# A change to a kernel

A Trainium2 kernel in raw Bass. Each change is traced through the code before it is run; then its result is given, and at the end why.

## The inputs

From the reference program:

~~~python
D_MODEL = 1024
BATCH = 1
SEQ = 256
DEPTH = 1
CHUNK = 64
MEM_LEN = 256
CONV_DIM = D_MODEL
CONV_WIDTH = 3
SB_HEADS = 16
SB_HEAD_DIM = 64
SB_DIM = SB_HEADS * SB_HEAD_DIM
SB_BLOCK = 128
X_HEADS = 4
X_HEAD_DIM = 256
X_DIM = X_HEADS * X_HEAD_DIM
N_BRANCH = 3
D_FF = 4 * D_MODEL
EPS = 1e-6
IN_SPLITS = [CONV_DIM, CONV_DIM, CONV_DIM, SB_DIM, SB_DIM, SB_DIM, X_DIM, N_BRANCH * D_MODEL]
IN_COLS = int(sum(IN_SPLITS))
DEPTH_2 = 2
FOX_HEADS = 8
FOX_HEAD_DIM = 64
FOX_WIDTH = FOX_HEADS * FOX_HEAD_DIM
RET_HEADS = 4
RET_HEAD_DIM = 128
RET_WIDTH = RET_HEADS * RET_HEAD_DIM
MIX_WIDTH = FOX_WIDTH + RET_WIDTH
IN_COLS_2 = 3 * FOX_WIDTH + FOX_HEADS + 4 * RET_WIDTH
D_FF_2 = 4 * D_MODEL
Q_BLOCK = 128
RET_CHUNK = 128
ROPE_BASE = 10000.0
LN_EPS = 1e-5
GN_EPS = 1e-5
DEEPNORM_ALPHA = (2 * DEPTH_2) ** 0.25
DEEPNORM_BETA = (8 * DEPTH_2) ** -0.25
_drawn_inputs = setup_inputs
def setup_inputs(seed=0):
    out = dict(first_inputs(seed))
    for name, value in second_inputs(seed + 1).items():
        if name != "x":
            out[name + "_2"] = value
    return out
def setup_inputs(seed=0):
    import zlib
    import numpy as np
    out = dict(_drawn_inputs(seed))
    spreads = {}
    factors = {'g_mix': 2.689,
     'g_mem': 8.0,
     'q_norm_g': 8.0,
     'k_norm_g': 8.0,
     'g_mlp': 3.034,
     'ret_gn_g_2': 8.0}
    for name, (base, spread) in spreads.items():
        noise = np.random.default_rng([zlib.crc32(name.encode()), seed]).standard_normal(out[name].shape)
        drawn = base * np.exp(spread * noise) if base else spread * noise
        out[name] = __import__('jax').numpy.asarray(drawn.astype(out[name].dtype))
    for name, factor in factors.items():
        out[name] = (out[name] * factor).astype(out[name].dtype)
    return out
~~~

## The kernel

This version passes the check below. Parts that the changes do not touch are left out, as marked.

~~~python
import numpy as np
import concourse.bass as bass
from concourse import mybir
from contextlib import ExitStack
F32 = mybir.dt.float32
F32R = mybir.dt.float32r
ALU = mybir.AluOpType
ACT = mybir.ActivationFunctionType
AX = mybir.AxisListType
P = 128
D = 1024
T = 256
KT = D // P
# ... lines 14 to 22 left out
SB0 = 10
# ... lines 24 to 28 left out
EVACS1, EVACS2 = 60, 12
FOX_HEADS, RET_HEADS = 8, 4
SB_PAIRS, X_HEADS = 8, 4
G_MIX, G_MEM, G_Q, G_K, CONVW = 0, 8, 16, 18, 20
# ... lines 33 to 39 stand in the diff
        self.eng, self.sem, self.base, self.n = eng, sem, base, 0
    def mark(self, ins):
        ins.then_inc(self.sem, 1)
        self.n += 1
    def settle(self):
        self.eng.wait_ge(self.sem, self.base + self.n)
def build(nc, mem_t, x_t, x, w1, w2, rows1, rows2, rows3, par1, par2, con1, con2, turns, out):
    with ExitStack() as ctx:
        def sb(name, shape, dt=F32):
            return ctx.enter_context(nc.sbuf_tensor(name, shape, dt))
        def sem(name):
            return ctx.enter_context(nc.semaphore(name))
# ... lines 52 to 59 left out
        B5, B6, B7 = (sb(f"B{i}", [P, KT, T]) for i in (5, 6, 7))
        spb = sb("spb", [P, 2, 2, 384])
        soft = sb("soft", [P, 2, 384])
        staged = sb("staged", [P, 2, 512])
        sqh = sb("sqh", [P, 2, 512])
        rs = sb("rs", [P, 3, T])
        cst = sb("cst", [P, CONSTS1])
        par = sb("par", [P, PARAMS1])
# ... lines 68 to 77 stand in the diff
        u, y = B4, B5
        kx, qx = B6, B7
        vx = B4[:, :, :].rearrange("p a t -> p (a t)")[:, 0:2 * D].rearrange("p (m n) -> p m n", m=2)
        ox = B3
# ... lines 82 to 91 left out
        hid_s = spb[:, :, :, :].rearrange("p a b t -> p (a b t)")[:, 0:1024].rearrange(
# ... lines 93 to 100 left out
        rott = soft[:, :, :].rearrange("p a t -> p (a t)")[:, 0:512].rearrange("p (h d j) -> p h d j", h=4, d=2)
# ... lines 102 to 107 left out
        con = B7[:, :, :].rearrange("p a t -> p (a t)")[:, 0:CONSTS2]
        cos_b = con[:, C_COS:C_COS + 128].rearrange("p (m j) -> p m j", m=2)
        sin_b = con[:, C_SIN:C_SIN + 256].rearrange("p (m d j) -> p m d j", m=2, d=2)
        decay = con[:, C_DECAY:C_DECAY + 4 * T].rearrange("p (h n) -> p h n", h=4)
        causal = con[:, C_CAUSAL:C_CAUSAL + 384]
        gate_rows = soft[0:FOX_HEADS, 0, 0:T]
# ... lines 114 to 119 stand in the diff
        aps = ctx.enter_context(nc.psum_tensor("aps", [P, 4, 512], F32))
        raw_loaded = [sem("raw_loaded0"), sem("raw_loaded1")]
        x_piece = [sem(f"x_piece{i}") for i in range(4)]
        w_piece = [sem(f"w_piece{i}") for i in range(8)]
        names = """qk_scaled front_g front_hi front_lo vs_var vs_log vs_scale mem_loaded x_loaded par_loaded cst_loaded con_loaded lpar_loaded out_stored
            hi_ready lo_ready gemm_done evac act_step dve_step pads
            nsq nsum nvar nlog nrow nt nhi nlo resid acc_ready sqsum rows_loaded gn_row_loaded
# ... lines 127 to 133 stand in the diff
            wf_hi_ready wf_lo_ready f_mm f_gate
            f_sp f_decay f_out f_in0 f_in1 fx_s fx_l fx_max fx_e fx_p fx_t fx_pt fx_o fx_ohi fx_oe
            rt_x rt_tr rt_c rg_sig rg_t rn_s rn_m rn_o gn_v gn_log gn_r gn_n gn_y gn_tr gn_hi gn_lo""".split()
# ... lines 137 to 142 left out
        def heads_bank(n, j):
            return aps[:, j if n < 3 else 2 + j, :]
        def acc(m, cp):
            return aps[:, 2 * m + cp, :]
# ... lines 147 to 150 left out
        def turned(m, j):
            return aps[:, 2 * m + j, :]
# ... lines 153 to 164 left out
        def retention_bank(h):
            return (aps[:, 0, :], aps[:, 1, :], gps[:, 1, :], gps[:, 3, :])[h]
        def retention_out(b):
            return (aps[:, 1, :], aps[:, 0, :])[b]
        def retention_turned(m):
            return aps[:, 2 + m, :]
        def rotated(u):
            return aps[:, 3 if u == 3 else 2, :]
        def blocks(cols):
            return [cols[:, t:t + 3:2].unsqueeze(2) for t in range(2)]
# ... lines 175 to 177 left out
        def _(sp):
# ... lines 179 to 189 left out
            sp.dma_start(cst[:, :], con1).then_inc(s["cst_loaded"], 16)
# ... lines 191 to 194 left out
            sp.dma_start(B7[:, :, :], mem_t.rearrange("(k p) t -> p k t", p=P)).then_inc(s["mem_loaded"], 16)
# ... lines 196 to 200 left out
            sp.wait_ge(s["sb_z"], SB_PAIRS)
# ... lines 202 to 209 left out
            sp.dma_start(g_mlp, rows1[0:1, :].to_broadcast([P, D])).then_inc(s["rows_loaded"], 16)
# ... lines 211 to 214 left out
            for ly in range(LAYERS):
# ... lines 216 to 226 left out
                sp.dma_start(gn_row, rows3[ly:ly + 1, :].to_broadcast([P, 4 * P])).then_inc(s["gn_row_loaded"], 16)
# ... lines 228 to 253 left out
        def _(act):
# ... lines 255 to 261 left out
            def split_gates(n):
                act.wait_ge(s["lpar_loaded"], 16 * (n + 1))
                act.activation(wf_hi[:, :], lpar[:, W_F:PARAMS2], ACT.Copy).then_inc(s["wf_hi_ready"], 1)
# ... lines 265 to 268 left out
            def evac(dst, src, done, scale=1.0):
                act.wait_ge(s["gemm_done"], done)
                act.activation(dst, src, ACT.Copy, scale=scale).then_inc(s["evac"], 1)
            def rsqrt_start(v, tmp, r0, done):
                st.mark(act.activation(tmp, v, ACT.Ln))
                st.settle()
                act.activation(r0, tmp, ACT.Exp, scale=-0.5).then_inc(done, 1)
            def squares(src, sq, q0, q1, done):
                act.activation(sq[:, 2 * q0:2 * q1, 0:T], src[:, 2 * q0:2 * q1, :], ACT.Square)\
                   .then_inc(done, 1)
# ... lines 279 to 335 left out
            def up_hi(n, ub, m):
                act.wait_ge(s["up_tr"], 2 * n + m + 1)
                act.activation(Q_hi[:, 0:4, m * P:(m + 1) * P], four(up_bank(0, m)), ACT.Copy)\
# ... lines 339 to 365 left out
                    split(h0, l0 + 33)
                    split_gates(n)
            def sb_out(i):
# ... lines 369 to 387 stand in the diff
                    for a in range(2):
                        c = 2 * m + a
                        ins = act.activation(B7[:, 4 + c, :], heads[:, m, a * T:(a + 1) * T], ACT.Square,
# ... lines 391 to 395 left out
            def cx_out(h):
                act.wait_ge(s["cx_o"], h + 1)
                act.activation(ox[:, 2 * h:2 * h + 2, :], two(aps[:, 2, :]), ACT.Copy)\
                   .then_inc(s["cx_oe"], 1)
            def cx_copy(h):
# ... lines 401 to 403 left out
                act.activation(xpt, aps[:, 3, :], ACT.Copy).then_inc(s["cx_pt"], 1)
            def cx_exp(h):
# ... lines 406 to 408 left out
                for t in range(2):
                    act.activation(xp[:, t, :], aps[:, h % 2, t * T:(t + 1) * T], ACT.Exp,
                                   bias=small[:, 1, 2 * h + t:2 * h + t + 1], scale=1.0 / 16,
                                   accum_out=small[:, 2, 2 * h + t:2 * h + t + 1]).then_inc(s["cx_exp"], 1)
            act.preload_act_table_set("natural_log_exp_and_others")
            def front_piece(k):
# ... lines 415 to 417 left out
                act.activation(Q_hi[:, k, :], B6[:, k, :], ACT.Identity, scale=par[:, G_MIX + k:G_MIX + k + 1])\
                   .then_inc(s["front_g"], 1)
                act.wait_ge(w_piece[k], 16)
                act.activation(w_hi[:, k // 4, c], raw[:, k // 4, c], ACT.Copy)\
                   .then_inc(s["hi_ready" if k % 4 == 3 else "front_hi"], 1)
            def values_out(j):
                for m in range(2):
                    act.wait_ge(s["gemm_done"], 2 * j + 2)
                    act.activation(chunk(vs, m, j), bank(2 * j + m), ACT.Identity,
                                   scale=small[:, 3, 2 + m:3 + m]).then_inc(s["evac"], 1)
# ... lines 428 to 449 left out
            for h in range(SQK, FFN1):
# ... lines 451 to 454 left out
                elif h < CC:
                    i = (h - SQK) // 2
                    if h % 2 == 0:
                        evac(qs[:, 2 * i:2 * i + 2, :], two(ps), h + 1, scale=0.125)
                    else:
                        evac(ks[:, 2 * i:2 * i + 2, :], two(ps), h + 1)
                elif h < CH:
                    i = h - CC
                    evac(u[:, 2 * i:2 * i + 2, 2:T + 2], two(ps), h + 1)
                elif h < MK:
# ... lines 465 to 468 left out
                elif h < MV or XQ <= h < XQ + 4:
# ... lines 470 to 475 left out
                elif h < XQ:
# ... lines 477 to 479 left out
                elif h < WO1:
# ... lines 481 to 485 left out
                    elif (h - 36) % 4 == 3:
# ... lines 487 to 490 left out
                elif h == WO1:
                    act.preload_act_table_set("natural_log_exp_and_others")
                if h in (GATED["conv"] + 4, WO1):
                    for m in range(2):
                        j = int(h == WO1)
                        act.wait_ge(s["mg_tr"], 2 * j + m + 1)
                        act.activation(operand(Q_hi, m, j), four(turned(m, j)), ACT.Copy)\
                           .then_inc(s["mg_hi"], 1)
                if h == MEM0:
                    act.wait_ge(s["mem_loaded"], 16)
                    for a in range(2):
# ... lines 502 to 515 stand in the diff
                    rms_hi(1, h - MEM0 - 2, B5, R_hi)
                if h in heads_ends:
                    head_log(heads_ends.index(h))
                if CV0 <= h < CV0 + 4:
# ... lines 520 to 522 left out
                    act.activation(R_hi[:, 2 * i:2 * i + 2, :], y[:, 2 * i:2 * i + 2, :], ACT.Copy)\
# ... lines 524 to 533 left out
                if h == GATED["x"] - 1:
                    act.wait_ge(s["gemm_done"], h + 1)
                    act.wait_ge(s["cx_oe"], X_HEADS)
                    for i in range(4):
                        act.activation(Q_hi[:, 2 * i:2 * i + 2, :], ox[:, 2 * i:2 * i + 2, :], ACT.Copy)\
# ... lines 539 to 546 left out
            for ly in range(LAYERS):
# ... lines 548 to 550 left out
                def fox_softplus():
                    act.wait_ge(s["f_gate"], ly + 1)
                    st.mark(act.activation(gate_tmp, gate_rows, ACT.Abs))
                    st.settle()
                    st.mark(act.activation(gate_tmp, gate_tmp, ACT.Exp, scale=-1.0))
                    st.settle()
                    act.activation(gate_tmp, gate_tmp, ACT.Ln, bias=one_col[0:FOX_HEADS, :]).then_inc(s["f_sp"], 1)
                def fox_out(c):
                    act.wait_ge(s["fx_o"], ly * 4 + c + 1)
                    act.activation(Q_hi[:, c, :], gps[:, 3, 0:T], ACT.Copy).then_inc(s["fx_ohi"], 1)
                def fox_copy(c):
                    act.wait_ge(s["fx_t"], ly * 4 + c + 1)
                    act.activation(fpt, aps[:, 2:4, 0:384], ACT.Copy).then_inc(s["fx_pt"], 1)
                def fox_exp(c):
                    act.wait_ge(s["fx_max"], ly * 4 + c + 1)
                    for hh in range(2):
                        for t, (c0, c1) in enumerate(((0, 128), (128, 384))):
                            i = 4 * c + 2 * hh + t
                            act.activation(fl[:, hh, c0:c1], fl[:, hh, c0:c1], ACT.Exp,
                                           bias=small[:, 1, i:i + 1], accum_out=small[:, 2, i:i + 1])\
                               .then_inc(s["fx_e"], 1)
                act.preload_act_table_set("natural_log_exp_and_others")
                def rotated_out(r):
                    act.wait_ge(s["rt_tr"], ly * 4 + r + 1)
                    act.activation((rq if r < 2 else rk)[:, :, (r % 2) * P:(r % 2 + 1) * P],
                                   four(rotated(r)), ACT.Copy).then_inc(s["rt_c"], 1)
                for l in range(LWO):
                    ps = bank(l + 2)
                    done = h0 + (l + 1)
# ... lines 580 to 588 left out
                    elif l == LRG + 1:
                        for m in range(2):
                            act.wait_ge(s["gemm_done"], done)
# ... lines 592 to 595 left out
                    if l == LFV + 1:
                        act.wait_ge(s["f_mm"], ly + 1)
                        act.activation(gate_rows, gps[0:FOX_HEADS, 3, 0:T], ACT.Identity,
                                       bias=lpar[0:FOX_HEADS, B_F:B_F + 1]).then_inc(s["f_gate"], 1)
# ... lines 600 to 615 left out
                for m in range(2):
# ... lines 617 to 620 left out
                    act.activation(gs[:, 36:40], gs[:, 52:56], ACT.Exp, scale=-0.5).then_inc(s["gn_log"], 1)
                for m in range(2):
                    gs = gn_stats[:, m, :]
                    act.wait_ge(s["gn_r"], ly * 2 + m + 1)
                    for h in range(RET_HEADS):
                        c = slice(h * P, (h + 1) * P)
                        ins = act.activation(ro[:, m, c], retention_out(m)[:, c], ACT.Identity,
                                             scale=gs[:, 44 + h:45 + h], bias=gs[:, 48 + h:49 + h])
# ... lines 629 to 643 left out
        def _(dve):
# ... lines 645 to 656 left out
            def newton(v, r0, a, r, done):
# ... lines 658 to 665 left out
                else:
                    ins.then_inc(done, 1)
# ... lines 668 to 716 left out
            def mlp_norm(last):
# ... lines 718 to 720 left out
                def rooted(m):
                    dve.wait_ge(s["t_sq"], 2 * m + 2)
                    st.settle()
                    dve.tensor_scalar(stats[:, m, 14:15], stats[:, m, 20:21], stats[:, m, 21:22],
                                      EPS_RMS, ALU.add, ALU.add).then_inc(s["t_var"], 1)
# ... lines 726 to 743 left out
            def layer_norm(n, out, hi, lo, last, amid=None):
# ... lines 745 to 756 left out
                def finished(m, j):
                    t = chunk(X, m, j)
                    dve.scalar_tensor_tensor(t, t, stats[:, m, 17:18], b_row[:, 512 * j:512 * (j + 1)],
                                             ALU.mult, ALU.add).then_inc(s["t_z"], 1)
# ... lines 761 to 788 left out
            def up(uu, par_, a):
                t0 = 4 * par_ + 2 * a
                dve.wait_ge(s["ffn_relu"], uu + 1)
                dve.tensor_tensor(hid_s[:, a, :], staged[:, a, :], staged[:, a, :], ALU.mult)\
# ... lines 793 to 795 left out
                dve.tensor_tensor(Q_lo[:, t0:t0 + 2, :], two(hid_s[:, a, :]),
                                  Q_hi[:, t0:t0 + 2, :].bitcast(F32), ALU.subtract)\
                   .then_inc(s["hidden"], 1)
            def up_square(ub, m):
                dve.wait_ge(s["ffn_relu"], ub + m + 1)
                dve.tensor_tensor(hid_s[:, m, :], staged[:, m, :], staged[:, m, :], ALU.mult)\
                   .then_inc(s["ffn_sq"], 1)
            def up_lo(ub, m):
                dve.wait_ge(s["ffn_hi"], ub + m + 1)
                t = Q_lo[:, 0:4, m * P:(m + 1) * P]
                dve.tensor_tensor(t, four(up_bank(0, m)),
                                  Q_hi[:, 0:4, m * P:(m + 1) * P].bitcast(F32), ALU.subtract)\
                   .then_inc(s["hidden"], 1)
            def ffn(h0, l0, n):
# ... lines 810 to 830 left out
                    up(ub + (14 + a), 1, a)
                    split(h0, l0 + 30 + a)
                if n < LAYERS:
# ... lines 834 to 866 stand in the diff
            def head_scale(n):
                dve.wait_ge(s["hd_var"], n + 1)
                dve.wait_ge(s["hd_log"], n + 1)
                newton(hd_v, hd_r0, hd_a, hd_r, s["hd_r"])
                dve.wait_ge(s["hd_r"], n + 1)
                for m in range(2):
                    for a in range(2):
                        c = 2 * m + a
                        t = heads[:, m, a * T:(a + 1) * T]
                        ins = dve.tensor_scalar(t, t, hd_r[:, c:c + 1], None, ALU.mult)
                ins.then_inc(s["hd_z"], 1)
            def head_gain(n):
# ... lines 879 to 882 left out
                for j in range(2):
                    dve.tensor_scalar(dst[:, 2 * p:2 * p + 2, j, :], two(heads_bank(n, j)),
                                      par[:, g + j:g + j + 1], None, ALU.mult).then_inc(s["hd_out"], 1)
            def cx_max(h):
                dve.wait_ge(s["cx_s"], h + 1)
                st.mark(dve.tensor_reduce(small[:, 0, 2 * h:2 * h + 2], two(aps[:, h % 2, :]),
                                          AX.X, ALU.max))
                st.settle()
                dve.tensor_scalar(small[:, 1, 2 * h:2 * h + 2], small[:, 0, 2 * h:2 * h + 2],
                                  -1.0 / 16, None, ALU.mult).then_inc(s["cx_max"], 1)
            def cx_scale(h):
                dve.wait_ge(s["cx_exp"], 2 * h + 2)
                st.mark(dve.reciprocal(small[:, 3, 2 * h:2 * h + 2], small[:, 2, 2 * h:2 * h + 2]))
                st.settle()
                for t in range(2):
                    ins = dve.tensor_scalar(xp[:, t, :], xp[:, t, :],
                                            small[:, 3, 2 * h + t:2 * h + t + 1], None, ALU.mult)
                ins.then_inc(s["cx_p"], 1)
            def front_piece(k):
                c = slice(k % 4 * 512, k % 4 * 512 + 512)
                dve.wait_ge(s["front_g"], k + 1)
                dve.scalar_tensor_tensor(Q_lo[:, k, :], B6[:, k, :], par[:, G_MIX + k:G_MIX + k + 1],
                                         Q_hi[:, k, :].bitcast(F32), ALU.mult, ALU.subtract)
# ... lines 906 to 909 left out
                dve.tensor_tensor(w_lo[:, k // 4, c], raw[:, k // 4, c], w_hi[:, k // 4, c].bitcast(F32),
                                  ALU.subtract).then_inc(s["lo_ready" if k % 4 == 3 else "front_lo"], 1)
# ... lines 912 to 919 left out
            dve.tensor_scalar(small[:, 0, 0:2], aps[:, 2, 0:2], 1.0 / D, EPS_RMS, ALU.mult, ALU.add)\
# ... lines 921 to 925 left out
            def scaled_half(i):
# ... lines 927 to 929 left out
                dve.scalar_tensor_tensor(dst[:, 0:2, :], two(gps[:, h % 3, :]), factor, rows(2, 2),
                                         ALU.mult, ALU.mult).then_inc(s["qk_scaled"], 1)
# ... lines 932 to 945 left out
            rms_lo(0, 3, B4, H_hi, H_lo)
            split(0, 7)
            dve.wait_ge(s["nlo"], 4)
# ... lines 949 to 964 stand in the diff
                    sg = two(staged[:, staged_n % 2, :])
                    staged_n += 1
                    if h < CB:
                        t = u[:, 2 * i:2 * i + 2, 2:T + 2]
                        dve.wait_ge(s["pads"], 1)
                        dve.tensor_tensor(t, t, sg, ALU.mult).then_inc(s["staged_free"], 1)
                        dve.wait_ge(s["staged_free"], staged_n)
                        for tap in (2, 1, 0):
                            for k in (2 * i, 2 * i + 1):
                                wc = par[:, CONVW + 8 * tap + k:CONVW + 8 * tap + k + 1]
                                if tap == 2:
                                    ins = dve.tensor_scalar(y[:, k, :], u[:, k, 2:T + 2], wc, None, ALU.mult)
                                else:
                                    ins = dve.scalar_tensor_tensor(y[:, k, :], u[:, k, tap:T + tap], wc,
                                                                   y[:, k, :], ALU.mult, ALU.add)
                            st.mark(ins)
                            st.settle()
                    else:
                        t = y[:, 2 * i:2 * i + 2, :]
                        dve.tensor_tensor(t, t, sg, ALU.mult).then_inc(s["staged_free"], 1)
                elif 36 <= h < WO1 and (h - 36) % 4 == 3:
                    for m in range(2):
# ... lines 987 to 990 left out
                        if h < GATED["x"]:
                            dve.tensor_tensor(t, sg, gg, ALU.mult).then_inc(s["staged_free"], 1)
                        else:
                            st.mark(dve.tensor_tensor(sg, sg, gg, ALU.mult))
                            st.settle()
                            dve.tensor_tensor(t, t, sg, ALU.add).then_inc(s["staged_free"], 1)
# ... lines 997 to 999 left out
                if h in (GATED["conv"] + 4, WO1):
                    for m in range(2):
                        j = int(h == WO1)
                        dve.wait_ge(s["mg_hi"], 2 * j + m + 1)
                        dve.tensor_tensor(operand(Q_lo, m, j), four(turned(m, j)),
                                          operand(Q_hi, m, j).bitcast(F32), ALU.subtract)\
# ... lines 1006 to 1011 left out
                if MEM0 + 2 <= h < MEM0 + 6:
                    q = h - MEM0 - 2
                    rms_tile(q, B7, B5, g_mem)
# ... lines 1015 to 1061 left out
            for ly in range(LAYERS):
# ... lines 1063 to 1066 left out
                def fox_decays():
# ... lines 1068 to 1070 left out
                    dve.tensor_tensor_scan(decays, one_col[0:FOX_HEADS, :].to_broadcast([FOX_HEADS, T]),
                                           gate_tmp, 0.0, ALU.mult, ALU.subtract).then_inc(s["f_decay"], 1)
                def fox_max(c):
# ... lines 1074 to 1087 left out
                    dve.tensor_tensor(diagonal, diagonal, block_mask, ALU.add).then_inc(s["fx_l"], 1)
# ... lines 1089 to 1095 left out
                def fox_scale(c):
# ... lines 1097 to 1102 left out
                    dve.tensor_tensor(fl[:, :, 128:384], fl[:, :, 128:384], second.to_broadcast([P, 2, T]),
                                      ALU.mult).then_inc(s["fx_p"], 1)
                def fox_out(c):
                    dve.wait_ge(s["fx_ohi"], ly * 4 + (c + 1))
                    dve.tensor_tensor(Q_lo[:, c, :], gps[:, 3, 0:T], Q_hi[:, c, :].bitcast(F32),
                                      ALU.subtract).then_inc(s["fx_oe"], 1)
                def rotate(u):
# ... lines 1110 to 1120 left out
                    dve.tensor_tensor(x, x, rott, ALU.add).then_inc(s["rt_x"], 1)
# ... lines 1122 to 1160 left out
                def gn_moments(m):
# ... lines 1162 to 1171 left out
                    dve.tensor_scalar(gs[:, 32:36], gs[:, 25:32:2], EPS_GN, None, ALU.add).then_inc(s["gn_v"], 1)
# ... lines 1173 to 1179 left out
                def gn_gated(m):
                    dve.wait_ge(s["gn_n"], ly * 2 + m + 1)
                    dve.tensor_tensor(ro[:, m, :], ro[:, m, :], rg[:, m, :], ALU.mult).then_inc(s["gn_y"], 1)
                def gn_lo(m):
                    dve.wait_ge(s["gn_hi"], ly * 2 + m + 1)
                    dve.tensor_tensor(operand(Q_lo, m, 1), four(retention_turned(m)),
                                      operand(Q_hi, m, 1).bitcast(F32), ALU.subtract).then_inc(s["gn_lo"], 1)
# ... lines 1187 to 1205 left out
        def _(pool):
            for ly in range(LAYERS):
# ... lines 1208 to 1210 left out
                pool.dma_start(B6[:, 0:4, :], turns[ly:ly + 1, 0:4, :].to_broadcast([P, 4, T])).then_inc(s["f_in0"], 16)
                pool.dma_start(B6[:, 4:8, :], turns[ly:ly + 1, 4:8, :].to_broadcast([P, 4, T])).then_inc(s["f_in1"], 16)
        @block.tensor
        def _(pe):
# ... lines 1215 to 1276 left out
            def turn_merged(j, m):
                pe.wait_ge(s["mg"], 2 * j + m + 1)
                for k in range(4):
                    ins = pe.transpose(turned(m, j)[:, k * P:(k + 1) * P],
                                       chunk(merged, m, j)[:, k * P:(k + 1) * P], ident)
# ... lines 1282 to 1293 left out
            def sum_tiles(src, tiles, out, start, stop):
                for k in tiles:
                    ins = pe.matmul(out, ones, src[:, k, 0:T], start=(start and k == tiles[0]),
                                    stop=(stop and k == tiles[-1]))
                return ins
            def ffn(h0, l0, n, src, ready, count, after):
# ... lines 1300 to 1322 left out
                for m in range(2):
                    pe.wait_ge(s["ffn_sq"], ub + m + 1)
                    for k in range(4):
                        ins = pe.transpose(up_bank(0, m)[:, k * P:(k + 1) * P],
                                           hid_s[:, m, k * P:(k + 1) * P], ident)
# ... lines 1328 to 1333 left out
                    down(hf, l0 + 8, 1, uf + 4)
                    up(hf, l0 + 10, 1, uf + 3)
                    down(hf, l0 + 12, 0, uf + 6)
# ... lines 1337 to 1365 stand in the diff
                                    start=False, stop=True)
                ins.then_inc(s["sb_o"], 1)
# ... lines 1368 to 1374 stand in the diff
                    for a in range(2):
                        for m in range(2):
                            c = a * T + m * P
                            ins = pe.transpose(heads_bank(n, j)[:, c:c + P],
                                               heads[:, m, a * T + j * P:a * T + (j + 1) * P], ident)
                ins.then_inc(s["hd_tr"], 1)
            def cx_scores(h):
# ... lines 1382 to 1384 left out
                for t in range(2):
                    for j in range(2):
                        ins = pe.matmul(aps[:, h % 2, t * T:(t + 1) * T],
# ... lines 1388 to 1390 left out
            def cx_transpose(h):
# ... lines 1392 to 1396 left out
                for m in range(2):
                    for t in range(2):
                        ins = pe.transpose(aps[:, 3, m * T + t * P:m * T + (t + 1) * P],
                                           xp[:, t, m * P:(m + 1) * P], ident)
                ins.then_inc(s["cx_t"], 1)
            def cx_values(h):
# ... lines 1403 to 1405 left out
                for j in range(2):
                    for m in range(2):
                        c = h * 256 + j * P
                        ins = pe.matmul(aps[:, 2, j * T:(j + 1) * T], vx[:, m, c:c + P],
# ... lines 1410 to 1428 left out
            for m in range(2):
                for j in range(2):
                    pe.matmul(aps[:, 2, m:m + 1], B5[:, j, m * P:(m + 1) * P], one_col,
                              start=(m == 0 and j == 0), stop=(j == 1), skip_group_check=True)
            sum_tiles(B5, (0, 1), aps[:, 3, 0:T], True, True).then_inc(s["nsum"], 1)
            for h in range(2, FFN1):
# ... lines 1435 to 1449 left out
                elif h < XQ + 4:
                    g = (h - XQ) % 2
                    tokens_half(0, h, g, ((h - g) % 3, (h - g + 1) % 3), H_hi, H_lo, h - 1 if g == 0 else None)
                elif h < WO1:
# ... lines 1454 to 1458 left out
                    elif h < GATED["conv"]:
                        if h == GATED["sb"] + 2:
                            pe.wait_ge(s["sb_olo"], SB_PAIRS)
# ... lines 1462 to 1473 left out
                elif h < WO1 + 2:
# ... lines 1475 to 1483 left out
                elif h == WO1 + 2:
# ... lines 1485 to 1491 left out
                if h == MEM0 + 2:
                    pe.wait_ge(s["nrow"], 1)
                    pe.wait_ge(s["sqsum"], 2)
                    sum_tiles(B5, (0, 1), aps[:, 3, 0:T], True, True).then_inc(s["nsum"], 1)
                if SB0 <= h <= SB0 + 18 and h % 2 == 0:
                    t = (h - SB0) // 2
                    if t >= 2:
                        sb_values(t - 2)
                    if t < SB_PAIRS:
                        if t % 2 == 0:
                            pe.wait_ge(s["evac"], SQK + t + 2)
# ... lines 1503 to 1510 stand in the diff
                if x0 + 2 <= h < x0 + 2 + X_HEADS:
                    cx_values(h - x0 - 2)
                if x0 + 1 <= h < x0 + 1 + X_HEADS:
# ... lines 1514 to 1519 left out
            for ly in range(LAYERS):
# ... lines 1521 to 1524 left out
                def fox_scores(c):
                    if c >= 1:
                        pe.wait_ge(s["fx_l"], ly * 4 + c)
                    for hh in range(2):
                        q, k = (b[64 * hh:64 * hh + 64, c, :] for b in (fq, fk))
                        pe.matmul(aps[:, hh, 0:128], q[:, 0:128], k[:, 0:128], start=True, stop=False,
                                  skip_group_check=True)
                        ins = pe.matmul(aps[:, hh, 128:384], q[:, 128:256], k, start=False, stop=True,
                                        skip_group_check=True)
                    ins.then_inc(s["fx_s"], 1)
                def fox_transpose(c):
# ... lines 1536 to 1539 left out
                    for hh in range(2):
                        for j in range(3):
                            ins = pe.transpose(aps[:, 2 + hh, j * P:(j + 1) * P],
                                               fl[:, hh, j * P:(j + 1) * P], ident)
                    ins.then_inc(s["fx_t"], 1)
                def fox_values(c):
# ... lines 1546 to 1548 left out
                    for hh in range(2):
                        d = 64 * (2 * c + hh)
                        o = gps[64 * hh:64 * hh + 64, 3, :]
                        pt = fpt[:, hh, :]
# ... lines 1553 to 1556 left out
                def turn_rotated(u):
                    pe.wait_ge(s["rt_x"], ly * 4 + u + 1)
                    for h in range(RET_HEADS):
                        c = slice(h * P, (h + 1) * P)
                        ins = pe.transpose(rotated(u)[:, c], turning[:, u, c], ident)
                    ins.then_inc(s["rt_tr"], 1)
                def retention_values(m):
                    o = retention_out(m)
                    for h in range(RET_HEADS):
# ... lines 1566 to 1568 left out
                        if m == 1:
                            ins = pe.matmul(o[:, c], inner[:, h, 256:384], rv[:, 1, c], start=False, stop=True,
                                            skip_group_check=True)
# ... lines 1572 to 1611 left out
                for l in range(LWO):
# ... lines 1613 to 1622 left out
                    elif l == LFV + 1:
# ... lines 1624 to 1631 left out
                    elif l in (LFQ, LFK, LFQ2, LFK2):
                        rows_first(g0, p + l, b, H_hi, H_lo)
                    elif l == LRV:
                        tokens_half(g0, p + l, 0, (b, (b + 1) % 3), H_hi, H_lo, ly * 2 + 1, "rg_t")
                    elif l % 2 == 0:
# ... lines 1637 to 1667 left out
                ffn(g0, p + LFFN, ly + 1, X, s["t_z"], 4 * (1 + 2 * ly),
                    (N_LN + 2 * ly + 1, 0, X, s["t_z"], 4 * (2 + 2 * ly)) if ly + 1 < LAYERS else None)
def shape_constants():
# ... lines 1671 to 1680 stand in the diff
    ang = np.arange(T, dtype=np.float32).reshape(2, P, 1) * inv
    cos, sin = np.cos(ang).transpose(1, 0, 2), np.sin(ang).transpose(1, 0, 2)
    c2[:, C_COS:C_COS + P] = cos.reshape(P, -1)
    c2[:, C_SIN:C_SIN + 2 * P] = np.stack([-sin, sin], axis=2).reshape(P, -1)
    log_g = np.log(1.0 - 2.0 ** (-5.0 - np.arange(RET_HEADS)))
    diff = np.arange(T)[None, :] - i[:, None]
    for h in range(RET_HEADS):
        c2[:, C_DECAY + h * T:C_DECAY + (h + 1) * T] = np.where(
            diff >= 0, np.exp(log_g[h] * np.maximum(diff, 0)) * P ** -0.5, 0.0)
    block = np.where(i[None, :] <= i[:, None], 0.0, -3.0e38)
    c2[:, C_CAUSAL:C_CAUSAL + P] = block
    c2[:, C_CAUSAL + 2 * P:C_CAUSAL + 3 * P] = block
    return c1, c2
def kernel(**inputs):
    import concourse.bacc as bacc
    from concourse.bass_utils import run_bass_kernel_spmd as run
    a = {k: np.ascontiguousarray(v) for k, v in inputs.items()}
# ... lines 1698 to 1703 left out
    def value_halves(w):
        return np.concatenate([deep_halves(w[:, c:c + 512]) for c in range(0, w.shape[1], 512)])
# ... lines 1706 to 1716 left out
    w1 = np.concatenate(
        [value_halves(win[:, 5 * D:6 * D]), np.stack([sq, sk], axis=1).reshape(-1, P, HALF), c_c, c_h, c_b, value_halves(kv[:, :D]),
# ... lines 1719 to 1723 left out
    for ly in range(LAYERS):
        w = a["w_in_2"][ly]
        fq, fk = halves(w[:, 0:512]), halves(w[:, 512:1024])
        w2.append(np.concatenate(
# ... lines 1728 to 1731 left out
    w2 = np.concatenate(w2)
    def cols(v):
        return v.reshape(-1, P).T
    par1 = np.concatenate([cols(a[n]) for n in ("g_mix", "g_mem", "q_norm_g", "k_norm_g")]
# ... lines 1736 to 1754 left out
~~~

## The check

Each version is built for the chip and then run in the instruction-level simulator with its race detector on. The run must end, and the outputs must be finite and agree with the reference within bounds. A version can fail by a data race, a semaphore race, a deadlock, NaN or inf, wrong values, a read of memory that it has not written, or a refusal by the build. The simulator fills memory that was never written with NaN and refuses most reads of bytes that still belong to an earlier tile.

## Change 1, to the kernel above

~~~diff
--- before.py
+++ after.py
@@ -33,7 +33,7 @@
 PARAMS1 = 44
 B_F, W_F, PARAMS2 = 0, 1, 65
 N_MLP, N_END, N_LN = 0, 1, 2
-C_ID, C_GT, C_LE, C_ONE, C_PAST, CONSTS1 = 0, 128, 256, 384, 512, 640
+C_ID, C_PAST, C_KEEP, C_ONE, CONSTS1 = 0, 128, 256, 384, 640
 C_COS, C_SIN, C_DECAY, C_CAUSAL, CONSTS2 = 0, 128, 384, 1408, 1792
 class Steps:
     def __init__(self, eng, sem, base=0):
@@ -68,10 +68,9 @@
         lpar = sb("lpar", [P, PARAMS2])
         wf_hi, wf_lo = sb("wf_hi", [P, PARAMS2 - W_F], F32R), sb("wf_lo", [P, PARAMS2 - W_F], F32R)
         small = sb("small", [P, 4, 16])
-        ident, gt = cst[:, C_ID:C_ID + P], cst[:, C_GT:C_GT + P]
-        le_one = cst[:, C_LE:C_LE + 2 * P]
-        le, ones = cst[:, C_LE:C_LE + P], cst[:, C_ONE:C_ONE + P]
+        ident, ones = cst[:, C_ID:C_ID + P], cst[:, C_ONE:C_ONE + P]
         past = cst[:, C_PAST:C_PAST + P]
+        keep = cst[:, C_KEEP:C_KEEP + 384]
         one_col = cst[:, C_ONE:C_ONE + 1]
         qs, ks = B1, B2
         vs = B3[:, :, :].rearrange("p a t -> p (a t)").rearrange("p (m n) -> p m n", m=2)
@@ -114,6 +113,7 @@
         gate_tmp = soft[0:FOX_HEADS, 1, 0:T]
         decays = rs[:, :, :].rearrange("p a t -> p (a t)")[0:FOX_HEADS, 256:512]
         bias = B6[:, :, :].rearrange("p h (t k) -> p h t k", t=2)
+        sb_pt = B7[:, 0:3, :].rearrange("p a t -> p (a t)").rearrange("p (h n) -> p h n", h=2)
         fl = spb[:, 0, :, :]
         fpt = spb[:, 1, :, :]
         gps = ctx.enter_context(nc.psum_tensor("gps", [P, 4, 512], F32))
@@ -127,7 +127,7 @@
             t_sq t_var t_log t_z t_tr
             up_tr
             staged_free conv_y cv_hi cv_lo
-            sb_z sb_sp sb_soft sb_lb sb_t sb_arg sb_e sb_a sb_o sb_ohi sb_olo
+            sb_z sb_past sb_full sb_sp sb_sum sb_suffix sb_arg sb_e sb_t sb_pt sb_o sb_ohi sb_olo
             hd_sq hd_var hd_log hd_r hd_z hd_tr hd_out
             cx_s cx_max cx_exp cx_p cx_t cx_pt cx_o cx_oe ox_hi ox_lo
             mg mg_tr mg_hi mg_lo ffn_relu ffn_sq ffn_hi hidden
@@ -369,19 +369,28 @@
                 act.wait_ge(s["sb_o"], i + 1)
                 act.activation(Q_hi[:, i, :], gps[:, 3, 0:T], ACT.Copy).then_inc(s["sb_ohi"], 1)
             def sb_softplus(i):
+                b = spb[:, i % 2, :, :]
                 act.wait_ge(s["sb_z"], i + 1)
                 if i >= 2:
-                    act.wait_ge(s["sb_o"], i - 1)
-                b = spb[:, i % 2, :, :]
-                st.mark(act.activation(b, aps[:, 0:2, 0:384], ACT.Abs))
+                    act.wait_ge(s["sb_t"], i - 1)
+                act.activation(b[:, :, 128:256], aps[:, 0:2, 128:256], ACT.Copy).then_inc(s["sb_full"], 1)
+                act.wait_ge(s["sb_past"], i + 1)
+                if i >= 1:
+                    act.wait_ge(s["sb_arg"], i)
+                st.mark(act.activation(soft[:, :, :], b, ACT.Abs))
                 st.settle()
-                st.mark(act.activation(b, b, ACT.Exp, scale=-1.0))
+                st.mark(act.activation(soft[:, :, :], soft[:, :, :], ACT.Exp, scale=-1.0))
                 st.settle()
-                act.activation(b, b, ACT.Ln, bias=one_col).then_inc(s["sb_sp"], 1)
+                act.activation(soft[:, :, :], soft[:, :, :], ACT.Ln, bias=one_col).then_inc(s["sb_sp"], 1)
             def sb_exp(i):
                 act.wait_ge(s["sb_arg"], i + 1)
                 b = spb[:, i % 2, :, :]
                 act.activation(b, b, ACT.Exp).then_inc(s["sb_e"], 1)
+            def sb_copy(i):
+                act.wait_ge(s["sb_t"], i + 1)
+                if i >= 1:
+                    act.wait_ge(s["sb_o"], i)
+                act.activation(sb_pt, aps[:, 2:4, 0:384], ACT.Copy).then_inc(s["sb_pt"], 1)
             def head_squares(n):
                 act.wait_ge(s["evac"], heads_ends[n] + 1)
                 for m in range(2):
@@ -502,14 +511,19 @@
                         squares(B7, B5, 2 * a, 2 * a + 2, s["nsq"])
                 if h == MEM0 + 2:
                     rms_start(1)
-                if SB0 <= h <= SB0 + 18 and h % 2 == 0:
+                if SB0 <= h <= SB0 + 18:
                     t = (h - SB0) // 2
-                    if t >= 2:
-                        sb_out(t - 2)
-                    if t < SB_PAIRS:
-                        sb_softplus(t)
-                    if 1 <= t <= SB_PAIRS:
-                        sb_exp(t - 1)
+                    if h % 2 == 0:
+                        if t >= 2:
+                            sb_out(t - 2)
+                        if t < SB_PAIRS:
+                            sb_softplus(t)
+                    elif t < SB_PAIRS:
+                        if t >= 1:
+                            sb_copy(t - 1)
+                        sb_exp(t)
+                    else:
+                        sb_copy(t - 1)
                 if h + 4 < FFN1 + 2:
                     split(0, h + 4)
                 if MEM0 + 2 <= h < MEM0 + 6:
@@ -834,33 +848,31 @@
                     split(h0, l0 + 32)
                     split(h0, l0 + 33)
                     split_gates(n)
-            diag2 = past.unsqueeze(1).to_broadcast([P, 2, P])
-            def mask_diagonals(b, done):
-                for hh in range(2):
-                    t = b[:, hh, :].rearrange("p (c n) -> p c n", c=3)[:, 0:3:2, :]
-                    ins = dve.tensor_tensor(t, t, diag2, ALU.mult)
-                ins.then_inc(done, 1)
             def sb_out(i):
                 dve.wait_ge(s["sb_ohi"], i + 1)
                 dve.tensor_tensor(Q_lo[:, i, :], gps[:, 3, 0:T], Q_hi[:, i, :].bitcast(F32),
                                   ALU.subtract).then_inc(s["sb_olo"], 1)
-            def sb_parts(i):
-                b, z = spb[:, i % 2, :, :], aps[:, 0:2, 0:384]
-                dve.wait_ge(s["sb_sp"], i + 1)
-                if i >= 1:
-                    dve.wait_ge(s["sb_t"], i)
-                st.mark(dve.scalar_tensor_tensor(soft[:, :, :], z, 0.0, b, ALU.max, ALU.add))
-                st.settle()
-                mask_diagonals(soft, s["sb_soft"])
-                dve.scalar_tensor_tensor(b, z, 0.0, b, ALU.min, ALU.subtract).then_inc(s["sb_lb"], 1)
+            def sb_masked(i):
+                b = spb[:, i % 2, :, :].rearrange("p h (c n) -> p h c n", c=3)
+                z = aps[:, 0:2, 0:384].rearrange("p h (c n) -> p h c n", c=3)
+                dve.wait_ge(s["sb_full"], i + 1)
+                if i >= 2:
+                    dve.wait_ge(s["sb_t"], i - 1)
+                dve.tensor_tensor(b[:, :, 0:3:2, :], z[:, :, 0:3:2, :],
+                                  past.unsqueeze(1).unsqueeze(1).to_broadcast([P, 2, 2, P]), ALU.add)\
+                   .then_inc(s["sb_past"], 1)
             def sb_arg(i):
                 b = spb[:, i % 2, :, :]
-                dve.wait_ge(s["sb_t"], i + 1)
-                dve.wait_ge(s["sb_lb"], i + 1)
-                dve.tensor_tensor(b, b, aps[:, 2:4, 0:384], ALU.subtract).then_inc(s["sb_arg"], 1)
-            def sb_mask(i):
-                dve.wait_ge(s["sb_e"], i + 1)
-                mask_diagonals(spb[:, i % 2, :, :], s["sb_a"])
+                dve.wait_ge(s["sb_sp"], i + 1)
+                dve.scalar_tensor_tensor(soft[:, :, :], b, 0.0, soft[:, :, :], ALU.max, ALU.add)\
+                   .then_inc(s["sb_sum"], 1)
+                dve.wait_ge(s["sb_sum"], i + 1)
+                for hh in range(2):
+                    ins = dve.tensor_tensor_scan(soft[:, hh, ::-1], keep[:, ::-1], soft[:, hh, ::-1], 0.0,
+                                                 ALU.mult, ALU.add)
+                ins.then_inc(s["sb_suffix"], 1)
+                dve.wait_ge(s["sb_suffix"], i + 1)
+                dve.tensor_tensor(b, b, soft[:, :, :], ALU.subtract).then_inc(s["sb_arg"], 1)
             def head_var(n):
                 dve.wait_ge(s["hd_sq"], n + 1)
                 dve.tensor_scalar(hd_v, hd_sum, 1.0 / 256, EPS_RMS, ALU.mult, ALU.add).then_inc(s["hd_var"], 1)
@@ -949,16 +961,15 @@
             dve.memset(u[:, :, 0:2], 0.0).then_inc(s["pads"], 1)
             staged_n = 0
             for h in range(SQK, FFN1):
-                if SB0 <= h <= SB0 + 18 and h % 2 == 0:
+                if SB0 <= h <= SB0 + 18:
                     t = (h - SB0) // 2
-                    if t >= 2:
-                        sb_out(t - 2)
-                    if 1 <= t <= SB_PAIRS:
-                        sb_arg(t - 1)
-                    if t < SB_PAIRS:
-                        sb_parts(t)
-                    if 1 <= t <= SB_PAIRS:
-                        sb_mask(t - 1)
+                    if h % 2 == 0:
+                        if t >= 2:
+                            sb_out(t - 2)
+                        if t < SB_PAIRS:
+                            sb_masked(t)
+                    elif t < SB_PAIRS:
+                        sb_arg(t)
                 if CH <= h < MK:
                     dve.wait_ge(s["evac"], h + 1)
                     i = (h - CH) % 4
@@ -1337,29 +1348,30 @@
                 last_down(l0 + 30, 1, ub + 16)
             def sb_scores(i):
                 if i >= 1:
-                    pe.wait_ge(s["sb_lb"], i)
+                    pe.wait_ge(s["sb_past"], i)
                 for hh in range(2):
                     q, k = qs[64 * hh:64 * hh + 64, i, :], ks[64 * hh:64 * hh + 64, i, :]
-                    pe.matmul(aps[:, hh, 0:256], k[:, 0:128], q, start=True, stop=True)
-                    ins = pe.matmul(aps[:, hh, 256:384], k[:, 128:256], q[:, 128:256],
-                                    start=True, stop=True)
+                    pe.matmul(aps[:, hh, 0:128], q[:, 0:128], k[:, 0:128], start=True, stop=False,
+                              skip_group_check=True)
+                    ins = pe.matmul(aps[:, hh, 128:384], q[:, 128:256], k, start=False, stop=True,
+                                    skip_group_check=True)
                 ins.then_inc(s["sb_z"], 1)
-            def sb_between(i):
-                pe.wait_ge(s["sb_soft"], i + 1)
+            def sb_transpose(i):
+                pe.wait_ge(s["sb_e"], i + 1)
                 if i >= 1:
-                    pe.wait_ge(s["sb_arg"], i)
+                    pe.wait_ge(s["sb_pt"], i)
                 for hh in range(2):
-                    pe.matmul(aps[:, 2 + hh, 0:384], gt, soft[:, hh, :], start=True, stop=False)
-                    ins = pe.matmul(aps[:, 2 + hh, 128:256], ones, soft[:, hh, 256:384],
-                                    start=False, stop=True)
+                    for j in range(3):
+                        ins = pe.transpose(aps[:, 2 + hh, j * P:(j + 1) * P],
+                                           spb[:, i % 2, hh, j * P:(j + 1) * P], ident)
                 ins.then_inc(s["sb_t"], 1)
             def sb_values(i):
-                pe.wait_ge(s["sb_a"], i + 1)
+                pe.wait_ge(s["sb_pt"], i + 1)
                 if i >= 1:
                     pe.wait_ge(s["sb_olo"], i)
                 for hh in range(2):
                     c = (2 * i + hh) * 64
-                    a = spb[:, i % 2, hh, :]
+                    a = sb_pt[:, hh, :]
                     out = gps[64 * hh:64 * hh + 64, 3, :]
                     pe.matmul(out[:, 0:256], vs[:, 0, c:c + 64], a[:, 0:256], start=True, stop=False)
                     ins = pe.matmul(out[:, 128:256], vs[:, 1, c:c + 64], a[:, 256:384],
@@ -1368,7 +1380,7 @@
             def turn_heads(n):
                 pe.wait_ge(s["hd_z"], n + 1)
                 if n == 0:
-                    pe.wait_ge(s["sb_lb"], SB_PAIRS)
+                    pe.wait_ge(s["sb_past"], SB_PAIRS)
                 else:
                     pe.wait_ge(s["hd_out"], 2 * n)
                 for j in range(2):
@@ -1503,8 +1515,8 @@
                         if t == 0:
                             pe.wait_ge(s["nrow"], 2)
                         sb_scores(t)
-                    if 1 <= t <= SB_PAIRS:
-                        sb_between(t - 1)
+                if SB0 + 3 <= h <= SB0 + 17 and h % 2:
+                    sb_transpose((h - SB0 - 3) // 2)
                 if h - 2 in heads_ends:
                     turn_heads(heads_ends.index(h - 2))
                 x0 = X0
@@ -1671,10 +1683,9 @@
     i = np.arange(P)
     c1 = np.zeros((P, CONSTS1), np.float32)
     c1[:, C_ID:C_ID + P] = np.eye(P)
-    c1[:, C_GT:C_GT + P] = i[:, None] > i[None, :]
-    c1[:, C_LE:C_LE + P] = i[:, None] <= i[None, :]
-    c1[:, C_ONE:C_ONE + P] = 1.0
-    c1[:, C_PAST:C_PAST + P] = i[:, None] < i[None, :]
+    c1[:, C_PAST:C_PAST + P] = np.where(i[None, :] < i[:, None], 0.0, -3.0e38)
+    c1[:, C_KEEP:C_KEEP + 384] = 1.0
+    c1[:, C_KEEP + 127:C_KEEP + 384:256] = 0.0
     c2 = np.zeros((P, CONSTS2), np.float32)
     half = P // 2
     inv = np.float32(10000.0) ** (-np.arange(half, dtype=np.float32) / np.float32(half))
~~~

### Trace

1. The hunks in order.
- Constants: `C_KEEP` covers 256:640, `C_ONE` 384:512; `CONSTS1` stays 640.
- Views: `gt`, `le`, `le_one` go; `keep` is new.
- `sb_pt`: a `[P, 2, 384]` view of `B7[:, 0:3, :]`.
- Semaphores: one more by count.
- ACT `sb_softplus` reworked, `sb_copy` new; the schedule now uses odd `h`.
- DVE `sb_masked` and a new `sb_arg`; `sb_parts`, `sb_mask` go; new schedule.
- PE `sb_scores` with queries on partitions, `sb_transpose` into `aps` banks 2 and 3, `sb_values` reading `sb_pt`.
- `turn_heads(0)` waits on `sb_past`; PE schedule.
- Host: additive mask `past`, and `keep`.

2. Constants. `C_KEEP + 127:C_KEEP + 384:256` gives columns 383 and 639, which are `keep[127]` and `keep[383]`. Are `ones` and `one_col` still ones? Columns 384:512 lie in the 1.0 fill and contain neither zero. Columns 0:640 are all written on the host and loaded under `cst_loaded`. Any use of `le` or `le_one` outside the printed lines cannot be checked here.

3. Scores. Bank `hh` receives query block 0 against keys 0:128 in columns 0:128 with `start=True`, then query block 1 against keys 0:256 in columns 128:384 with `start=False`. The Trainium skill, "PSUM — Partial Sum Buffer", states that a first matmul clears the written bits of the whole bank on the quadrants it writes, and that a later matmul overwrites where a bit is clear. The first output spans 128 partitions, so columns 128:384 are overwritten, not added to.

4. Mask and weights. Blocks 0 and 2 are the diagonals, taken by `0:3:2`; `past[p, j]` is 0 for j < p, the strict past. For a masked entry b ≈ -3e38: Abs 3e38, Exp 0, Ln(1) = 0, max(b, 0) + 0 = 0. The final b − suffix stays finite and Exp gives 0. Row 0 of block 0 is all zero weights, with no division.

The reversed scan computes state = keep·state + soft from column 383 down. At 383 the state is 0; at 127 keep is 0, so query block 1's sum does not leak into block 0. Each column holds the inclusive suffix sum of softplus. The old argument was log σ(z) − exclusive suffix = z − softplus(z) − exclusive suffix, which equals z − inclusive suffix. The formulas agree.

5. Transposes. Column block j of `spb` goes to block j of bank 2 + hh: [keys 0, queries 0], [keys 0, queries 1], [keys 1, queries 1]. `sb_values` reads `a[:, 0:256]` with `vs[:, 0]` and `a[:, 256:384]` with `vs[:, 1]` into `out[:, 128:256]`, matching that layout.

6. Operands. `sb_masked` has one PSUM input, one SBUF broadcast, three free dims. The scan's inputs are both SBUF from partition 0, with step −1; whether a scan accepts a negative step, the Trainium skill does not say, so this stays open. `sb_copy` reads two PSUM banks on ACT, which has PSUM access.

7. Schedule. h = 10: PE scores(0), ACT softplus(0), DVE masked(0). h = 11: DVE arg(0), ACT exp(0). h = 13: PE transpose(0), ACT copy(0), exp(1). h = 14: values(0), out(0). h = 27: transpose(7), copy(7) through the `else` branch (t = 8). h = 28: values(7), out(7). Every stage runs 8 times. Within a step the chain z → full → past → sp → arg → e → t → pt → o → ohi → olo points forward in each queue. softplus(2) at h = 14 needs `sb_t` ≥ 1, from h = 13. copy(1) at h = 15 needs `sb_o` ≥ 1, from h = 14. No cycle appears among these waits.

8. Banks 0, 1, `spb` and `soft`.
- ACT's copy finishes before DVE reads the bank (`sb_full`); scores(i+1) waits `sb_past` ≥ i+1, which covers both readers.
- `spb` slot reuse waits `sb_t` ≥ i − 1, the transpose of i − 2, on both engines.
- Abs into `soft` waits `sb_arg` ≥ i, the last DVE read, and `sb_past`, which follows `sb_full`.
- The DVE chain is fenced by `sb_sum` and `sb_suffix`.
- `turn_heads(0)` writes banks 0 and 1 after `sb_past` ≥ 8.
These are ordered.

9. transpose(0) at h = 13 follows the `sum_tiles` into `aps[:, 3, 0:T]` only if `MEM0 + 2` ≤ 12. `MEM0` is not printed. The `t == 0` wait `pe.wait_ge(s["nrow"], 2)` at h = 10 needs the second `nsum`, which PE issues at h = `MEM0 + 2`, earlier in the same loop body. So `MEM0 + 2` ≤ 10, and bank 3's norm readers finish before scores(0). Later transposes wait `sb_pt` ≥ i. The last reader, copy(7), is waited for by values(7) at h = 28.

10. `sb_pt` is bytes of `B7` tiles 0 to 2. Who else touches them?
- The memory load and `squares(B7, B5, ...)` at `MEM0`; these precede `nsum` and so `nrow` ≥ 2.
- DVE `rms_tile(q, B7, B5, g_mem)` for h in `MEM0 + 2` to `MEM0 + 5`, at most h = 13. Tiles 0 to 2 fall to q = 0 and 1 if each q takes two of eight tiles, at h ≤ 11. With `MEM0` = 8, q = 1 is issued at the end of DVE step 11, after arg(0). copy(0) waits `sb_t` ≥ 1, which follows `sb_e` and `sb_arg` ≥ 1, issued before q = 1. That chain does not cover q = 1. ACT however runs `rms_hi(1, h - MEM0 - 2, B5, R_hi)` at the end of step 11, reading the `B5` tiles that `rms_tile` produces, before copy(0) at step 13. The bodies of `rms_hi` and `rms_tile` are left out.
- `head_squares` writes `B7[:, 4 + c, :]`, tiles 4 to 7, disjoint from `sb_pt`.
- `qx = B7` is written by `head_gain` after `turn_heads` for n ≥ 2, at h ≥ `XQ`, well past values(7) in PE order. It is gated by `hd_tr`, and the same page states that matmuls complete in program order.
- `con` in `B7` is loaded by a DMA whose waits are left out; the printed SP wait nearby is `sb_z` ≥ 8. If that wait gated `con`, it would already collide with `qx`, which is used later, so `con` must load after the last read of `qx`.

11. Removed waits. `sb_softplus` lost `sb_o` ≥ i − 1; `spb` is now last read by the transpose, covered by `sb_t`. `sb_between`'s `sb_arg` wait guarded banks 2 and 3, now `sb_pt`. `soft` was read by PE, now by no one in the stick-breaking part after arg(7). Each semaphore has one incrementing engine, once per pair.

12. Weighing. No printed line gives a certain fault. The riskiest new access is copy(0) writing `sb_pt` over `B7` tiles the memory norm reads; the printed closure is `rms_hi(1, ...)` ahead of it on ACT, with `nrow` ≥ 2 bounding `MEM0`. Below it rank a refusal of the reversed in-place scan and rounding differences in the scan. The forecast is a pass.

Verdict before the run: it passes the check (chance of passing: 66 in 100).

### Result

The version passed the check. It also gave the right result on a Trainium2 chip.

## Why change 1 passed

A near version failed with a data race:

~~~text
PsumBankConflict: PSUM bank conflict (core 0): DVE READ(aps) and the earlier Activation READ(aps) both use PSUM bank 4, partitions 0-31, and nothing orders them: the earlier instruction is Activation instruction #54 and engine DVE is only synchronized with Activation instructions through #51.
Prior Instruction I-455 : ACT Activation wait:S[sb_z]>=1 out=[dt.float32@spb_set+128:[[1536, 128], [384, 2], [1, 128]]] in=[dt.float32@aps_set+128:[[2048, 128], [512, 2], [1, 128]], 0, 1, 0] func=ActivationFunctionType.Copy  update:S[sb_full]++1
[cut]
~~~

From that version to this one:

~~~diff
--- before.py
+++ after.py
@@ -375,5 +375,4 @@
                     act.wait_ge(s["sb_t"], i - 1)
                 act.activation(b[:, :, 128:256], aps[:, 0:2, 128:256], ACT.Copy).then_inc(s["sb_full"], 1)
-                act.wait_ge(s["sb_full"], i + 1)
                 act.wait_ge(s["sb_past"], i + 1)
                 if i >= 1:
@@ -857,5 +856,5 @@
                 b = spb[:, i % 2, :, :].rearrange("p h (c n) -> p h c n", c=3)
                 z = aps[:, 0:2, 0:384].rearrange("p h (c n) -> p h c n", c=3)
-                dve.wait_ge(s["sb_z"], i + 1)
+                dve.wait_ge(s["sb_full"], i + 1)
                 if i >= 2:
                     dve.wait_ge(s["sb_t"], i - 1)
@@ -1351,5 +1350,4 @@
                 if i >= 1:
                     pe.wait_ge(s["sb_past"], i)
-                    pe.wait_ge(s["sb_full"], i)
                 for hh in range(2):
                     q, k = qs[64 * hh:64 * hh + 64, i, :], ks[64 * hh:64 * hh + 64, i, :]
@@ -1384,5 +1382,4 @@
                 if n == 0:
                     pe.wait_ge(s["sb_past"], SB_PAIRS)
-                    pe.wait_ge(s["sb_full"], SB_PAIRS)
                 else:
                     pe.wait_ge(s["hd_out"], 2 * n)
~~~

The score banks `aps[:, 0:2]` have two readers on different engines. ScalarE copies `aps[:, 0:2, 128:256]` in `sb_softplus`, and VectorE reads blocks `0:3:2` of `z` in `sb_masked`. The columns are disjoint, but the banks and partitions are the same.

The Trainium skill, "PSUM — Partial Sum Buffer", states the deciding rule: two engines on one bank and 32-partition quadrant collide, read against read and at different columns included. The message applies the same rule.

`dve.wait_ge(s["sb_full"], i + 1)` keeps it right: VectorE starts only after the copy completes. The near version waited on `s["sb_z"]` there, so both engines were released by the same matmul. The message names the prior instruction, I-455, the Copy with `wait:S[sb_z]>=1` and `update:S[sb_full]++1`. The DVE instruction is cut from the message; it is likely the `tensor_tensor` of `sb_masked(0)`.

That one wait also makes three removed waits redundant. `sb_past` now implies `sb_full`, so the Abs on ScalarE, `sb_scores` and `turn_heads(0)` need only `sb_past`. By that rule the near version would raise a collision error on a chip if the two reads overlapped in time; no chip run of it is shown. In the kernel before the change, `sb_parts` waited on `sb_sp` before reading `z`.

The trace in hindsight. Step 1 miscounts the semaphores: the `sb_` line grows from 11 names to 13, two more and not one. Step 9's first bound is off by one: `sum_tiles` comes before `sb_transpose` in the loop body, so `MEM0 + 2` ≤ 13 would already put it first. Neither slip affects the verdict. Step 8 decided it by noting that `sb_full` orders the ScalarE copy before VectorE's bank read and that `sb_past` covers both readers. It did not state the bank collision rule, and step 12 ranked the `sb_pt` write over `B7` as the riskiest access instead. Step 9's bound on `MEM0` and step 10's ordering through `rms_hi`, `rms_tile`, `head_gain` and the `con` load rested on left-out lines; the run with the race detector found no race there. Step 6's doubt about the reversed scan is settled: it built, and the chip gave the right result.

To carry over. When a change splits the evacuation of one PSUM bank between ScalarE and VectorE, check that one engine waits on the other's completion semaphore, not merely on the matmul's, even where both only read and the columns are disjoint.
